# Two-layer transformer decoder step with retention, window and memory attention

A Trainium2 kernel in Tile, and a series of changes to it. Each change is traced through the code, then its result is given.

The activations `X` stay in SBUF as eight chunks of 128 features by 320 tokens, 256 of the prompt and 64 of the samples. Weights and cached inputs come in 174 groups through the three `stage` slots; `split` turns each weight group into a rounded part `hi` and a remainder `lo`, and `gemm2` adds three matmuls per chunk into `mm` banks before it calls `evac` on them. In the window attention `w1` makes masked softmax rows, `w2f` transposes them and `w3` multiplies by the values, and `slot` spreads these three steps between the weight products. They share five `w2` slots in SBUF and four `at` banks in PSUM. No semaphore is written by hand: accesses are ordered by their order in the code, and a tile waits for a slot until the last reader of an earlier tile of its tag is done.

## The inputs

The reference program's inputs, by name, type and shape:

~~~text
x_prompt: float32 [1, 256, 1024]
x_sample: float32 [8, 8, 1024]
state_ret: float32 [1, 8, 4, 128, 256]
cache_win_k: float32 [1, 8, 128, 4, 64]
cache_win_v: float32 [1, 8, 128, 4, 64]
cache_mem_k: float32 [2, 8, 256, 4, 256]
cache_mem_v: float32 [2, 8, 256, 4, 256]
mem_prompt: float32 [1, 256, 1024]
g_mix: float32 [2, 1024]
w_in_e: float32 [1, 1024, 5120]
sgu_ln_g: float32 [1, 1024]
sgu_ln_b: float32 [1, 1024]
w_spatial: float32 [1, 4, 128, 128]
b_spatial: float32 [1, 4, 128]
w_out_e: float32 [1, 2048, 1024]
w_qkv_o: float32 [1, 1024, 1536]
b_qkv_o: float32 [1, 1536]
sinks: float32 [1, 16]
w_out_o: float32 [1, 1024, 1024]
b_out_o: float32 [1, 1024]
g_cross: float32 [2, 1024]
g_mem: float32 [2, 1024]
w_mq: float32 [2, 1024, 1024]
w_mk: float32 [2, 1024, 1024]
w_mv: float32 [2, 1024, 1024]
w_mo: float32 [2, 1024, 1024]
g_ffn: float32 [2, 1024]
w_up: float32 [2, 1024, 4096]
w_down: float32 [2, 4096, 1024]
g_final: float32 [1024]
~~~

## The kernel

This version passes the check below. Parts that the changes do not touch are left out, as marked.

~~~python
from contextlib import ExitStack
import numpy as np
import concourse.bass as bass
import concourse.tile as tile
from concourse import mybir
from concourse._compat import with_exitstack
F32 = mybir.dt.float32
F32R = mybir.dt.float32r
I32 = mybir.dt.int32
AF = mybir.ActivationFunctionType
ALU = mybir.AluOpType
AXX = mybir.AxisListType.X
PSUM = bass.MemoryType.PSUM
P = 128
NT = 320
NPR = 256
KC = 8
EPS = 1e-6
GC = 0.7978845608028654
GA = 0.044715
NGROUPS = 174
NEG = -1.0e30
W2 = 5
CV = {}
_o = 0
for _n, _w in (("g_mix0", 8), ("g_cross0", 8), ("g_ffn0", 8), ("g_mix1", 8), ("g_cross1", 8), ("g_ffn1", 8),
               ("g_final", 8), ("g_mem0", 8), ("g_mem1", 8), ("b_qk", 10), ("b_out", 8), ("sink_s", 1),
               ("sink_p", 16), ("zeta", 4), ("zeta_s", 4), ("kmask", 8)):
    CV[_n] = (_o, _w)
    _o += _w
CVW = _o
CE = {}
_o = 0
for _n, _w in (("cos", 320), ("sin", 320), ("dec", 512), ("xi", 512), ("xi_s", 256),
               ("wt", 512), ("wd_s", 256), ("bs", 4 * 136)):
    CE[_n] = (_o, _w)
    _o += _w
CEW = _o
CSW = max(CEW, 3072)
CO = {}
_o = 0
for _n, _w in (("cos", 320), ("sin", 320), ("m1", 256), ("ms_c", 128), ("ms_n", 512), ("bv", 256)):
    CO[_n] = (_o, _w)
    _o += _w
COW = _o
@with_exitstack
def decoder_step(ctx: ExitStack, tc: tile.TileContext, d, plan):
    nc = tc.nc
    V, A, G, T, S = nc.vector, nc.scalar, nc.gpsimd, nc.tensor, nc.sync
    pool = ctx.enter_context(tc.tile_pool(name="sb", bufs=1))
    pmm = ctx.enter_context(tc.tile_pool(name="pmm", bufs=1, space=PSUM))
    cnt = [0]
    def sb(shape, tag, bufs=1, dt=F32):
        cnt[0] += 1
        return pool.tile(list(shape), dt, tag=tag, bufs=bufs, name=f"{tag}_{cnt[0]}")
    def bank(kind="mm"):
        cnt[0] += 1
        return pmm.tile([P, 512], F32, tag=kind, bufs=4, name=f"{kind}_{cnt[0]}")
    X = sb([P, KC, NT], "X")
    cv = sb([P, CVW], "cv")
    ident = sb([P, P], "ident")
    ones = sb([P, P], "ones")
    ssq = sb([P, 384], "ssq")
    rsM = sb([P, 2], "rsM")
    RBM = sb([P, NPR], "RBM")
    def cvc(name, i=0, n=1):
        o = CV[name][0] + i
        return cv[:, o:o + n]
    A.dma_start(cv, d["cv"])
    A.dma_start(ident, d["ident"])
    for c in range(0, KC, 2):
        S.dma_start(X[:, c:c + 2].rearrange("p c t -> p (c t)"), d["x"][:, c * NT:(c + 2) * NT])
    V.memset(ones, 1.0)
    G.memset(ssq, 0.0)
    nsink = sb([P, 17], "nsink")
    def nxt(key):
        i = len(plan)
        plan.append(key)
        t = sb([P, 2048], "stage", 3)
        S.dma_start(t, d["ws"][i])
        return t
    def split(st):
        out = []
        for hf in range(2):
            src = st[:, hf * 1024:(hf + 1) * 1024]
            hi = sb([P, 1024], "whi", 4, F32R)
            lo = sb([P, 1024], "wlo", 4, F32R)
            A.activation(hi, src, AF.Copy)
            V.tensor_tensor(lo, src, hi.bitcast(F32), op=ALU.subtract)
            out.append((hi, lo))
        return out
    def gemm2(key, ah, al, n, evac, k0=0, nk=KC):
        hl = split(nxt(key))
        npair = KC // nk
        for pr in range(npair):
            ps = [bank(), bank()]
            for k in range(nk):
                for oc in range(2):
                    o = k * 256 * npair + (2 * pr + oc) * P
                    hi, lo = hl[o // 1024]
                    o %= 1024
                    T.matmul(ps[oc][:, :n], hi[:, o:o + P], ah[:, k0 + k, :n], start=(k == 0), stop=False)
                    T.matmul(ps[oc][:, :n], hi[:, o:o + P], al[:, k0 + k, :n], start=False, stop=False)
                    T.matmul(ps[oc][:, :n], lo[:, o:o + P], ah[:, k0 + k, :n], start=False, stop=(k == nk - 1))
            if npair == 1:
                evac(ps)
            else:
                evac(ps, pr)
    def gemm_tok(keys, ah, al, stk, nw, evac, mid=None):
        nt = 2 if stk is None else 3
        ps = [bank() for _ in range(nt)]
        kper = 2048 // nw
        k = 0
        for key in keys:
            hl = split(nxt(key))
            for kk in range(kper):
                hi, lo = hl[kk * nw // 1024]
                o = (kk * nw) % 1024
                f, l = (k == 0), (k == KC - 1)
                for tb in range(2):
                    c = slice(tb * P, (tb + 1) * P)
                    T.matmul(ps[tb][:, :nw], ah[:, k, c], hi[:, o:o + nw], start=f, stop=False)
                    T.matmul(ps[tb][:, :nw], ah[:, k, c], lo[:, o:o + nw], start=False, stop=False)
                    T.matmul(ps[tb][:, :nw], al[:, k, c], hi[:, o:o + nw], start=False, stop=l)
                if nt == 3:
                    T.matmul(ps[2][:, :nw], stk[:, k, :], hi[:, o:o + nw], start=f, stop=False)
                    T.matmul(ps[2][:, :nw], stk[:, k, :], lo[:, o:o + nw], start=False, stop=l)
                k += 1
            if mid is not None and k < KC:
                mid()
        evac(ps)
    def rsqrt_into(y, t, shape):
# ... lines 133 to 135 left out
        for _ in range(3):
            V.tensor_tensor(u, y, y, op=ALU.mult)
            V.scalar_tensor_tensor(u, u, -0.5, t, op0=ALU.mult, op1=ALU.mult)
            V.scalar_tensor_tensor(y, u, 1.5, y, op0=ALU.add, op1=ALU.mult)
    def rstd_of(sq, nb, y, RB, ncol):
        ps = bank("at")
        for j in range(nb):
            T.matmul(ps[:, j:j + 1], sq[:, j * P:(j + 1) * P], ones[:, 0:1], start=True, stop=True)
        t = sb([P, nb], "nw_t", 2)
        V.tensor_scalar(t, ps[:, :nb], 1.0 / 1024.0, EPS, op0=ALU.mult, op1=ALU.add)
        rsqrt_into(y, t, [P, nb])
        dg = sb([P, 512], "w2", W2)
        pb = bank("at")
        for j in range(nb):
            w = min(P, ncol - j * P)
            V.tensor_scalar(dg[:w, j * P:j * P + w], ident[:w, :w], y[:w, j:j + 1], None, op0=ALU.mult)
            T.matmul(pb[:, j * P:j * P + w], ones[:w, :], dg[:w, j * P:j * P + w], start=True, stop=True)
        if RB is not None:
            A.activation(RB, pb[:, :ncol], AF.Copy)
        return pb
    class Norm:
        def __init__(self, gname):
            self.g = gname
        def square(self, c, first):
            if c == 0:
                A.activation(ssq[:, :NT], X[:, c], AF.Square)
                return
            t = sb([P, NT], "sqt", 2)
            if first and c % 2:
                V.tensor_tensor(t, X[:, c], X[:, c], op=ALU.mult)
            else:
                A.activation(t, X[:, c], AF.Square)
            e = V if c == KC - 1 else G
            e.tensor_tensor(ssq[:, :NT], ssq[:, :NT], t, op=ALU.add)
# ... lines 170 to 179 left out
        def finish(self, dup=False):
            if dup:
                G.tensor_copy(ssq[:, NT:384], ssq[:, NPR:NT])
            self.rs = sb([P, 3], "rs", 2)
            self.RB = sb([P, NT], "RB", 2)
            rstd_of(ssq, 3, self.rs, self.RB, NT)
# ... lines 186 to 207 left out
    def run(tasks):
        for t in tasks:
            t()
    zt = [None]
    def new_z():
        zt[0] = sb([P, 2080], "Z")
        G.memset(zt[0], 0.0)
# ... lines 215 to 220 left out
    class Mem:
# ... lines 222 to 245 left out
        def mk(self, g):
            if g == 0:
                self.mkT = sb([P, 2048], "k8a").rearrange("p (c t) -> p c t", c=KC)
            def evac(ps):
                for i in range(2):
                    V.tensor_tensor(self.mkT[:, 2 * g + i], ps[i][:, :NPR], RBM, op=ALU.mult)
            gemm2(("w_mk", self.l, g), self.mh, self.ml, NPR, evac)
            if g == 3:
                out("mem_k", self.l, self.mkT.rearrange("p c m -> p (c m)"))
        def mv(self, b, mid=None):
            if b == 0:
                self.MV = sb([P, 2048], "k8b").rearrange("p (c t) -> p c t", c=2)
            def evac(ps):
                for mc in range(2):
                    A.activation(self.MV[:, mc, b * 512:(b + 1) * 512], ps[mc], AF.Copy, scale=rsM[:, mc:mc + 1])
            gemm_tok([("w_mv", self.l, b, 0), ("w_mv", self.l, b, 1)], self.mh, self.ml, None, 512, evac, mid)
            if b == 1:
                out("mem_v", self.l, self.MV.rearrange("p c m -> p (c m)"))
    class Cross:
        SC = 1.0 / 16.0
        def __init__(self, l, nm, mem, nxt_norm):
            self.l, self.nm, self.mem, self.nn = l, nm, mem, nxt_norm
            self.ss, self.pp, self.sm, self.rr = {}, {}, {}, {}
# ... lines 269 to 275 left out
        def mq(self, g):
            def evac(ps):
                for i in range(2):
                    c = 2 * g + i
                    for bg in range(2):
                        o = NPR + bg * 32
                        V.tensor_tensor(zdiag(c, bg),
                                        ps[i][:, o:o + 32].rearrange("p (b t) -> p b t", b=4),
                                        self.nm.RB[:, o:o + 32].rearrange("p (b t) -> p b t", b=4), op=ALU.mult)
                    V.tensor_tensor(self.QP[:, c], ps[i][:, :NPR], self.nm.RB[:, :NPR], op=ALU.mult)
            gemm2(("w_mq", self.l, g), self.nm.h, self.nm.l, NT, evac)
        def kc(self, hp, b):
            if b == 0:
                self.ss[hp] = bank("at")
# ... lines 290 to 331 left out
        def s2(self, n, hp):
# ... lines 333 to 337 left out
            A.activation(self.PT[:, 2 * hp:2 * hp + 2, :, n * P:(n + 1) * P],
                         tp.rearrange("p (h c q) -> p h c q", h=2, c=2), AF.Copy)
        def vc(self, hp, b):
            if b == 0:
                self.ss[hp] = bank("at")
# ... lines 343 to 353 left out
        def pv(self, hp):
# ... lines 355 to 357 left out
            for h2 in range(2):
                h = 2 * hp + h2
                for dc in range(2):
# ... lines 361 to 368 left out
                    V.tensor_tensor(self.OL[:, c], po[:, :NT], self.OH[:, c].bitcast(F32), op=ALU.subtract)
        def mo(self, kh, g):
            nn = self.nn if kh == 1 else None
            gemm2(("w_mo", self.l, kh, g), self.OH, self.OL, NT,
                  lambda ps, pr: resid(ps, 4 * g + 2 * pr, nn), k0=4 * kh, nk=4)
    def cross(l, nm, mem, nn, ahead):
        c = Cross(l, nm, mem, nn)
        c.start()
# ... lines 377 to 405 left out
        else:
# ... lines 407 to 419 left out
            c.s2(1, 0)
            mem.mk(3)
            c.sample_tr(1)
            c.s1(0, 1)
            c.s1(1, 1)
            c.vc(0, 0)
            c.vc(0, 1)
            mem.mv(0, lambda: (c.s2(0, 1), c.vc(0, 2), c.s2(1, 1)))
            c.vc(0, 3)
            mem.mv(1, lambda: c.vc(1, 0))
        c.pv(0)
        if ahead:
            c.vc(1, 0)
        c.vc(1, 1)
        c.mo(0, 0)
        c.vc(1, 2)
        c.vc(1, 3)
        c.mo(0, 1)
        c.pv(1)
        c.mo(1, 0)
        c.mo(1, 1)
        nn.finish()
    def mlp(l, nm, nn, hook=None):
        HQ = {}
        def up(q):
            hh = sb([P, KC, NT], "HH", 2, F32R)
            hl = sb([P, KC, NT], "HL", 2, F32R)
            HQ[q] = (hh, hl)
            for g in range(4):
                def evac(ps, g=g):
                    for i in range(2):
                        c = 2 * g + i
                        t = sb([P, NT], "t0", 2)
                        V.scalar_tensor_tensor(t, ps[i][:, :NT], 0.0, nm.RB, op0=ALU.max, op1=ALU.mult)
                        s = sb([P, NT], "t1", 3)
                        A.activation(s, t, AF.Square)
                        A.activation(hh[:, c], s, AF.Copy)
                        V.tensor_tensor(hl[:, c], s, hh[:, c].bitcast(F32), op=ALU.subtract)
                gemm2(("w_up", l, q * 4 + g), nm.h, nm.l, NT, evac)
        def down(q):
            hh, hl = HQ.pop(q)
            for g in range(4):
                gemm2(("w_down", l, q, g), hh, hl, NT, lambda ps, g=g: resid(ps, 2 * g, nn if q == 3 else None))
        up(0)
        up(1)
        down(0)
        up(2)
        down(1)
        up(3)
        down(2)
        down(3)
    nm = Norm("g_mix0")
    for c in range(KC):
        nm.chunk(c, sq=False)
        nm.square(c, True)
    nm.finish(dup=True)
    ce = sb([P, CSW], "cst")[:, :CEW]
    def cec(name, i=0, n=None):
        o, w = CE[name]
        return ce[:, o + i:o + (w if n is None else i + n)]
    lngb = sb([P, KC, NT], "HH", 2).rearrange("p a c -> p (a c)")[:, :2048]
    XS = sb([P, KC, NT], "HL", 2, F32R).rearrange("p a c -> p (a c)")[:, :1024]
    XS = stacked(nm, XS.rearrange("p (k c) -> p k c", k=KC))
    cs4 = sb([P, 1024], "k4")
    ctr, strr = cs4[:, 0:NT], cs4[:, NT:2 * NT]
    QK = sb([P, 3200], "k10")[:, :2560].rearrange("p (c t) -> p c t", c=8)
    Qf, Kf = QK[:, 0:4], QK[:, 4:8]
    V.tensor_scalar(nsink, cv[:, CV["sink_s"][0]:CV["sink_s"][0] + 17], -1.0, None, op0=ALU.mult)
    A.dma_start(ce[:, :640], d["ce"][:, :640])
    V.tensor_tensor(ctr, cec("cos"), nm.RB, op=ALU.mult)
    V.tensor_tensor(strr, cec("sin"), nm.RB, op=ALU.mult)
    for qk in range(2):
        for g in range(2):
            def evac(ps, qk=qk, g=g):
                for i in range(2):
                    sw = sb([P, NT], "t0", 2)
                    A.activation(sw[0:64], ps[i][64:128, :NT], AF.Copy)
                    A.activation(sw[64:128], ps[i][0:64, :NT], AF.Copy)
                    a = sb([P, NT], "t1", 3)
                    V.tensor_tensor(a, ps[i][:, :NT], ctr, op=ALU.mult)
                    G.tensor_tensor(sw, sw, strr, op=ALU.mult)
                    V.tensor_tensor(QK[:, qk * 4 + 2 * g + i], a, sw, op=ALU.add)
            gemm2(("w_in", "fm", 2048 + qk * 512 + g * 256), nm.h, nm.l, NT, evac)
            if qk == 0 and g == 0:
                S.dma_start(ce[:, 640:], d["ce"][:, 640:])
                S.dma_start(lngb, d["lngb"])
                lngb = lngb.rearrange("p (a c) -> p a c", a=2)
    wt = cec("wt").rearrange("p (g t) -> p g t", g=4)
    wts = cec("wd_s")[:64].rearrange("p (g t) -> p g t", g=4)
    decs = cec("wd_s")[64:128]
    G.affine_select(out=wt, in_=wt, pattern=[[0, 4], [1, P]], compare_op=ALU.is_ge, fill=0.0,
                    base=0, channel_multiplier=-1)
    G.affine_select(out=wts, in_=wts, pattern=[[0, 4], [1, 64]], compare_op=ALU.is_ge, fill=0.0,
                    base=0, channel_multiplier=-1)
    new_z()
    va = sb([P, KC, NT], "HH", 2).rearrange("p a c -> p (a c)")
    vr = sb([P, KC, NT], "HL", 2).rearrange("p a c -> p (a c)")
    kb8 = sb([P, 2048], "k8b")
    VA = [va[:, 0:1024], va[:, 1024:2048], kb8[:64, 0:1024]]
    VR = [vr[:, 0:1024], vr[:, 1024:2048], kb8[64:128, 0:1024]]
    decay = [1.0 - 2.0 ** (-5.0 - h) for h in range(4)]
    ka8 = sb([P, 2048], "k8a")
    scT = [ka8[:, 0:512], ka8[:, 512:1024]]
    scS = kb8[64:128, 1024:1280]
    kz = [ka8[:, 1024:1536], ka8[:, 1536:2048], kb8[64:128, 1280:1792]]
    qxi = cec("xi").rearrange("p (h t) -> p h t", h=4)
    def ret_scores():
        for n in range(2):
            sp = bank("at")
            for h in range(4):
                c = slice(n * P, (n + 1) * P)
                T.matmul(sp[:, h * P:(h + 1) * P], Kf[:, h, c], Qf[:, h, c], start=True, stop=True)
            V.tensor_tensor(scT[n], sp, cec("dec"), op=ALU.mult)
        sp = bank("at")
        for h in range(4):
            T.matmul(sp[64:128, h * 64:(h + 1) * 64], Kf[:, h, NPR:NT], Qf[:, h, NPR:NT], start=True, stop=True)
        V.tensor_tensor(scS, sp[64:128, :256], decs, op=ALU.mult)
        G.tensor_tensor(qxi, Qf[:, :, P:2 * P], qxi, op=ALU.mult)
        xis = cec("xi_s").rearrange("p (h t) -> p h t", h=4)
        for h in range(4):
            for bg in range(2):
# ... lines 541 to 543 left out
    def ret_kz():
        for n in range(3):
            r = slice(0, P) if n < 2 else slice(64, P)
            o = n * P if n < 2 else NT - P
            tp = bank("at")
            for h in range(4):
                T.transpose(tp[:, h * P:(h + 1) * P], Kf[:, h, o:o + P], ident)
            for h in range(4):
                V.tensor_scalar(kz[n][:, h * P:(h + 1) * P], tp[r, h * P:(h + 1) * P],
# ... lines 553 to 555 left out
        def evac(ps, blk=blk):
            for tb in range(3):
                w = P if tb < 2 else 64
                z = sb([P, 512], "w2", W2)
                if tb < 2:
                    A.activation(z, ps[tb], AF.Copy, scale=nm.rs[:, tb:tb + 1])
                else:
                    fs = fold_sample(ps[2], 512, False)
                    V.tensor_scalar(z[:64], fs, nm.rs[:64, 2:3], None, op0=ALU.mult)
                p = sb([P, 512], "w2", W2)
                A.activation(p[:w], z[:w], AF.Square)
                V.scalar_tensor_tensor(p[:w], p[:w], 1.0 / GA, z[:w], op0=ALU.add, op1=ALU.mult)
                A.activation(p[:w], p[:w], AF.Tanh, scale=GC * GA)
                o = VA[tb][:, blk * 512:(blk + 1) * 512]
                V.scalar_tensor_tensor(o, p[:w], 1.0, z[:w], op0=ALU.add, op1=ALU.mult)
                V.bn_stats(stats[:w, tb, blk], o)
# ... lines 572 to 592 left out
        def evac(ps, blk=blk):
            cs = slice(blk * 512, (blk + 1) * 512)
            for tb in range(2):
                A.activation(VR[tb][:, cs], ps[tb], AF.Copy, scale=nm.rs[:, tb:tb + 1])
            fs = fold_sample(ps[2], 512, True)
            V.tensor_scalar(VR[2][:, cs], fs, nm.rs[64:128, 2:3], None, op0=ALU.mult)
        gemm_tok([("w_in", "tok", 3072 + blk * 512, kh) for kh in range(2)], nm.h, nm.l, XS, 512, evac,
                 mid=(layer_norm if blk == 0 else None))
    ON = [None]
    ST = sb([P, 1024], "k4").rearrange("p (h e) -> p h e", h=4)
    po_t, oo_t = {}, {}
    def ret_o(n, hp):
# ... lines 605 to 612 left out
        ret_rms([po[:, 0:256], po[:, 256:512]], (n, hp))
    def ret_rms(parts, key):
        k = len(parts)
        ssx = sb([P, 2], "e_ss", 3)
# ... lines 617 to 704 left out
    for g in range(4):
        def evac(ps, g=g):
            for i in range(2):
# ... lines 708 to 713 left out
                A.activation(p, p, AF.Tanh, scale=GC * GA)
                mp = bank("at")
                for tb in range(2):
                    T.matmul(mp[:, tb * P:(tb + 1) * P], VA[tb][:, c * P:(c + 1) * P], wt[:, g], start=True, stop=True)
# ... lines 718 to 728 left out
                V.tensor_tensor(ALl[:, c], z, AHh[:, c].bitcast(F32), op=ALU.subtract)
        gemm2(("w_in", "fm", g * 256), nm.h, nm.l, NT, evac)
        step()
    for g in range(4):
        gemm2(("w_out_e", 0, g), AHh, ALl, NT, lambda ps, g=g: resid(ps, 2 * g, None))
        step()
    while side:
        step()
    BH = sb([P, KC, NT], "HH", 2, F32R)
    BL = sb([P, KC, NT], "HL", 2, F32R)
    for g in range(4):
        def evac(ps, g=g):
            for i in range(2):
                c = 2 * g + i
                z = sb([P, NT], "t0", 2)
                V.tensor_tensor(z, ps[i][:, :NT], nm.RB, op=ALU.mult)
                p = sb([P, NT], "t1", 3)
                A.activation(p, z, AF.Tanh, scale=0.5)
                V.scalar_tensor_tensor(z, p, 1.0, z, op0=ALU.add, op1=ALU.mult)
                V.scalar_tensor_tensor(z, z, 0.5, ON[0][:, c], op0=ALU.mult, op1=ALU.mult)
                A.activation(BH[:, c], z, AF.Copy)
                V.tensor_tensor(BL[:, c], z, BH[:, c].bitcast(F32), op=ALU.subtract)
        gemm2(("w_in", "fm", 4096 + g * 256), nm.h, nm.l, NT, evac)
    mem0 = Mem(0)
    mem0.prep()
    nc0 = Norm("g_cross0")
    for g in range(4):
        gemm2(("w_out_e", 1, g), BH, BL, NT, lambda ps, g=g: resid(ps, 2 * g, nc0))
    nc0.finish()
    nf = Norm("g_ffn0")
    cross(0, nc0, mem0, nf, False)
    nm = Norm("g_mix1")
    mlp(0, nf, nm)
    nm.finish(dup=True)
    cst1 = sb([P, CSW], "cst")
    co = cst1[:, :COW]
    A.dma_start(co, d["co"])
    def coc(name):
        o, w = CO[name]
        return co[:, o:o + w]
    XS = stacked(nm, sb([P, KC, P], "k4", 1, F32R))
    QA = sb([P, 3200], "k10").rearrange("p (c t) -> p c t", c=10)
    QAv = QA.rearrange("p (g f) t -> p g f t", f=2)
    cosw, sinw = coc("cos"), coc("sin")
    m1 = coc("m1")
    VW = cst1[:, COW:COW + 768].rearrange("p (b c) -> p b c", b=3)
    bv = coc("bv")
    khl = sb([P, 2, 4, 256], "k8b", 1, F32R)
    def qk_group(g):
        def evac(ps):
            za = sb([P, NT], "t0", 2)
            zb = sb([P, NT], "t0", 2)
            V.tensor_tensor(za, ps[0][:, :NT], nm.RB, op=ALU.mult)
            V.tensor_tensor(zb, ps[1][:, :NT], nm.RB, op=ALU.mult)
            ba, bb = cvc("b_qk", 2 * g), cvc("b_qk", 2 * g + 1)
            p = sb([P, NT], "t1", 3)
            q = sb([P, NT], "t1", 3)
            V.scalar_tensor_tensor(p, za, ba, cosw, op0=ALU.add, op1=ALU.mult)
            V.scalar_tensor_tensor(q, zb, bb, sinw, op0=ALU.add, op1=ALU.mult)
            G.tensor_tensor(QA[:, 2 * g], p, q, op=ALU.subtract)
            p = sb([P, NT], "t1", 3)
            q = sb([P, NT], "t1", 3)
            V.scalar_tensor_tensor(p, za, ba, sinw, op0=ALU.add, op1=ALU.mult)
            V.scalar_tensor_tensor(q, zb, bb, cosw, op0=ALU.add, op1=ALU.mult)
            G.tensor_tensor(QA[:, 2 * g + 1], p, q, op=ALU.add)
        gemm2(("w_qkv", g), nm.h, nm.l, NT, evac)
    def hilo(src, w):
        hi = sb([P, 512], "w2", W2, F32R)[:, :w]
        lo = sb([P, 512], "w2", W2, F32R)[:, :w]
        if len(src.shape) == 3:
            hi = hi.rearrange("p (g t) -> p g t", g=src.shape[1])
            lo = lo.rearrange("p (g t) -> p g t", g=src.shape[1])
        A.activation(hi, src, AF.Copy)
        V.tensor_tensor(lo, src, hi.bitcast(F32), op=ALU.subtract)
        return hi.bitcast(F32), lo.bitcast(F32)
    def stack_k():
        for f in range(2):
            hl = hilo(QA[:, 8 + f, :NPR], NPR)
            for kv in range(4):
                r = slice(32 * kv, 32 * kv + 32)
                for x in range(2):
                    for du in range(2):
                        q = (f + 2 * du) * 32
                        if du:
                            V.tensor_copy(khl[q:q + 32, x, kv], hl[x][r])
                        else:
                            A.activation(khl[q:q + 32, x, kv], hl[x][r], AF.Copy)
    sq_t = {}
    def stack_q(gp):
        sq = sb([P, 2080], "Z", 1, F32R)[:, :2048].rearrange("p (k g t) -> p k g t", k=4, g=2)
        for f in range(2):
            hl = hilo(QAv[:, 2 * gp:2 * gp + 2, f, :NPR], 512)
            for kv in range(4):
                r = slice(32 * kv, 32 * kv + 32)
                for x in range(2):
                    q = (f + 2 * x) * 32
                    if x:
                        V.tensor_copy(sq[q:q + 32, kv], hl[x][r])
                    else:
                        A.activation(sq[q:q + 32, kv], hl[x][r], AF.Copy)
        sq_t[gp] = sq
    isc = 0.125
    OH = sb([P, KC, NT], "HH", 2, F32R)
    OL = sb([P, KC, NT], "HL", 2, F32R)
# ... lines 833 to 856 left out
    us, up_, uo = {}, {}, {}
    def w1(u):
        n, gp, pr, kv = units[u]
        heads = [(k, g) for k in ((2 * pr, 2 * pr + 1) if n == 0 else (kv,)) for g in range(2)]
        nh = len(heads)
        kw = 512 // nh
        s = sb([P, 512], "w2", W2).rearrange("p (h k) -> p h k", k=kw)
        mx = sb([P, nh], "w_mx", 4)
        msk = m1[:, P:256] if n == 0 else m1
        for j, (k, g) in enumerate(heads):
            if j % 2 == 0:
                sp = bank("at")
            o = (j % 2) * 256
            for x in range(2):
                T.matmul(sp[:, o:o + 256], sq_t[gp][:, k, g, n * P:(n + 1) * P], khl[:, x, k],
                         start=(x == 0), stop=(x == 1))
            V.tensor_tensor_reduce(out=s[:, j], in0=sp[:, o:o + kw], in1=msk, op0=ALU.add, op1=ALU.max,
                                   scale=1.0, scalar=NEG, accum_out=mx[:, j:j + 1])
        sums = sb([P, nh], "w_sm", 4)
        if n == 0:
            for i in range(2):
                i0 = CV["sink_p"][0] - CV["sink_s"][0] + (2 * pr + i) * 4 + 2 * gp
                sink_softmax(s[:, 2 * i:2 * i + 2], 2, mx[:, 2 * i:2 * i + 2], nsink[:, i0:i0 + 2],
                             cvc("sink_p", (2 * pr + i) * 4 + 2 * gp, 2), sums[:, 2 * i:2 * i + 2], True)
        else:
            i0 = CV["sink_p"][0] - CV["sink_s"][0] + kv * 4 + 2 * gp
            sink_softmax(s, 2, mx, nsink[:, i0:i0 + 2], cvc("sink_p", kv * 4 + 2 * gp, 2), sums, True)
        us[u] = s
    def w2f(u):
        n, gp, pr, kv = units[u]
        s = us.pop(u)
        tp = bank("at")
        pt = sb([P, 512], "w2", W2)
        for j in range(4):
            if n == 0:
                T.transpose(tp[:, j * P:(j + 1) * P], s[:, j], ident)
            else:
                T.transpose(tp[:, j * P:(j + 1) * P], s[:, j % 2, (j // 2) * P:(j // 2 + 1) * P], ident)
        A.activation(pt, tp, AF.Copy)
        up_[u] = pt
    def w3(u):
        n, gp, pr, kv = units[u]
        pt = up_.pop(u)
        first = n == 0 or kv % 2 == 0
        if first:
            uo[n, gp, pr] = bank("at")
        po = uo[n, gp, pr]
        for i in range(2):
            k = 2 * pr + i if n == 0 else kv
            ro = slice((k % 2) * 64, (k % 2) * 64 + 64)
            kb = 0 if n == 0 else i
            T.matmul(po[ro, :256], VW[:, kb, k * 64:(k + 1) * 64], pt[:, i * 256:(i + 1) * 256],
                     start=(n == 0 or i == 0), stop=(n == 0 or i == 1))
        if n == 0 or kv % 2 == 1:
            src = po[:, :256].rearrange("p (g q) -> p g q", g=2)
            c0 = pr * 4 + 2 * gp
            oh = OH[:, c0:c0 + 2, n * P:(n + 1) * P]
            A.activation(oh, src, AF.Copy)
            V.tensor_tensor(OL[:, c0:c0 + 2, n * P:(n + 1) * P], src, oh.bitcast(F32), op=ALU.subtract)
    sm_ = {}
    def ws_prep():
        qb = sb([P, KC, NT], "XH").rearrange("p a c -> p (a c)")[:, :2048]
        qb = qb.rearrange("p (f b k x) -> p f b k x", f=2, b=8, k=4)
        G.memset(qb, 0.0)
        for f in range(2):
            for kv in range(4):
                r = slice(32 * kv, 32 * kv + 32)
                G.tensor_copy(qb[r, f, :, kv].rearrange("p b (g t) -> p b g t", g=4),
                              QAv[r, 0:4, f, NPR:NT].rearrange("p g (b t) -> p b g t", b=8))
        xl = sb([P, KC, NT], "XL").rearrange("p a c -> p (a c)")
        sm_["qb"] = qb
        sm_["sw"] = xl[:, :1536].rearrange("p (b k) -> p b k", b=8)
        sm_["ptc"] = xl[:, 1536:2560].rearrange("p (b k) -> p b k", b=8)
        sm_["ptn"] = sb([P, 1024], "k4")[64:128].rearrange("p (b k) -> p b k", b=8)
    def ws_scores(half):
        qb, sw = sm_["qb"], sm_["sw"]
        if half == 0:
            sm_["kt"] = nxt(("wk",)).rearrange("p (f b s) -> p f b s", f=2, b=8)
            G.dma_start(d["wk_s"], sm_["kt"][:, :, :, 8:P])
        kt = sm_["kt"]
        msn = coc("ms_n").rearrange("p (b k) -> p b k", b=8)
        msc = coc("ms_c")
        for bp in range(2 * half, 2 * half + 2):
            sp = bank("at")
            for b2 in range(2):
                b = 2 * bp + b2
                for f in range(2):
                    lq = qb[:, f, b].rearrange("p k x -> p (k x)")
                    T.matmul(sp[:, b2 * 192:b2 * 192 + P], lq, kt[:, f, b], start=(f == 0), stop=(f == 1))
                for f in range(2):
                    lq = qb[:, f, b].rearrange("p k x -> p (k x)")
                    T.matmul(sp[:, b2 * 192 + P:b2 * 192 + 192], lq, QAv[:, 4, f, NPR:NT], start=(f == 0), stop=(f == 1))
            spv = sp[:, :384].rearrange("p (b k) -> p b k", b=2)
            V.tensor_tensor(sw[:, 2 * bp:2 * bp + 2, 0:P], spv[:, :, 0:P],
                            msc.unsqueeze(1).to_broadcast([P, 2, P]), op=ALU.add)
            V.tensor_tensor(sw[:, 2 * bp:2 * bp + 2, P:192], spv[:, :, P:192], msn[:, 2 * bp:2 * bp + 2], op=ALU.add)
        mx = sb([P, 4], "w_mx", 4)
        sums = sb([P, 4], "w_sm", 4)
        s = sw[:, 4 * half:4 * half + 4]
        V.tensor_reduce(mx, s, axis=AXX, op=ALU.max)
        sink_softmax(s, 4, mx, nsink[:, 0:1], cvc("sink_s"), sums, False)
    def ws_tr(q4):
        sw, ptc, ptn = sm_["sw"], sm_["ptc"], sm_["ptn"]
        tp = bank("at")
        tn = bank("at")
        for j in range(4):
            b = q4 * 4 + j
            T.transpose(tp[:, j * P:(j + 1) * P], sw[:, b, 0:P], ident)
            T.transpose(tn[:, j * P:(j + 1) * P], sw[:, b, 64:192], ident)
        A.activation(ptc[:, q4 * 4:q4 * 4 + 4], tp.rearrange("p (b x) -> p b x", b=4), AF.Copy)
        V.tensor_copy(ptn[:, q4 * 4:q4 * 4 + 4], tn[64:128].rearrange("p (b x) -> p b x", b=4))
    def ws_pv():
        ptc, ptn = sm_["ptc"], sm_["ptn"]
        vt = nxt(("wv",)).rearrange("p (b c) -> p b c", b=8)
        G.dma_start(d["wv_s"], vt[8:P])
        for pr in range(2):
            po = bank("at")
            for b in range(8):
                o = po[:, b * 64:(b + 1) * 64]
# ... lines 976 to 986 left out
    def evac(ps):
        for tb in range(2):
            V.scalar_tensor_tensor(VW[:, tb], ps[tb][:, :256], nm.rs[:, tb:tb + 1], bv, op0=ALU.mult, op1=ALU.add)
        fs = fold_sample(ps[2], 256, True)
        V.scalar_tensor_tensor(VW[64:128, 2], fs, nm.rs[64:128, 2:3], bv[64:128], op0=ALU.mult, op1=ALU.add)
    qk_group(0)
    stack_k()
    qk_group(1)
    gemm_tok([("w_qkv", 5)], nm.h, nm.l, XS, 256, evac)
    stack_q(0)
    G.dma_start(d["wk_p"], QA[:, 8:10, P:2 * P])
    G.dma_start(d["wk_n"], QA[:, 8:10, NPR:NT])
    G.dma_start(d["wv_p"], VW[:, 1])
    G.dma_start(d["wv_n"], VW[64:128, 2])
    mem1 = Mem(1)
    def slot(i):
        for u in (2 * i - 4, 2 * i - 3):
            if 0 <= u < 12:
                w3(u)
        for u in (2 * i - 2, 2 * i - 1):
            if 0 <= u < 12:
                w2f(u)
        for u in (2 * i, 2 * i + 1):
            if u < 12:
                w1(u)
    qk_group(2)
    slot(0)
    qk_group(3)
    slot(1)
    mem1.prep()
    mem1.mk(0)
    ws_prep()
    slot(2)
    stack_q(1)
    mem1.mk(1)
    slot(3)
    mem1.mk(2)
    slot(4)
    mem1.mk(3)
    slot(5)
    ws_scores(0)
    mem1.mv(0, lambda: (slot(6), ws_scores(1)))
    slot(7)
    ws_tr(0)
    mem1.mv(1, lambda: (ws_tr(1), ws_pv()))
    new_z()
    nc1 = Norm("g_cross1")
    for g in range(4):
        gemm2(("w_out_o", g), OH, OL, NT, lambda ps, g=g: resid(ps, 2 * g, nc1, "b_out"))
    nc1.finish()
    nf = Norm("g_ffn1")
    cross(1, nc1, mem1, nf, True)
    class Final:
        def chunk(self, c):
            if c == 0:
                self.Y = sb([P, 3200], "k10")[:, :2560].rearrange("p (c t) -> p c t", c=8)
                self.ps = bank("at")
            t = sb([P, NT], "sqt", 2)
            A.activation(t, X[:, c], AF.Square)
            T.matmul(self.ps[:, :NT], ones, t, start=(c == 0), stop=(c == KC - 1))
            A.activation(self.Y[:, c], X[:, c], AF.Copy, scale=cvc("g_final", c))
    fin = Final()
    mlp(1, nf, fin)
    t = sb([P, NT], "t0", 2)
    V.tensor_scalar(t, fin.ps[:, :NT], 1.0 / 1024.0, EPS, op0=ALU.mult, op1=ALU.add)
    r = sb([P, NT], "t1", 3)
    u = sb([P, NT], "t1", 3)
    V.tensor_scalar(u.bitcast(I32), t.bitcast(I32), 1, None, op0=ALU.logical_shift_right)
    V.tensor_scalar(r.bitcast(I32), u.bitcast(I32), -1.0, float(0x5F3759DF), op0=ALU.mult, op1=ALU.add)
    for _ in range(3):
        V.tensor_tensor(u, r, r, op=ALU.mult)
        V.scalar_tensor_tensor(u, u, -0.5, t, op0=ALU.mult, op1=ALU.mult)
        V.scalar_tensor_tensor(r, u, 1.5, r, op0=ALU.add, op1=ALU.mult)
    for c in range(0, KC, 2):
        V.tensor_tensor(fin.Y[:, c:c + 2], fin.Y[:, c:c + 2], r.unsqueeze(1).to_broadcast([P, 2, NT]), op=ALU.mult)
        S.dma_start(d["y"][:, c * NT:(c + 2) * NT], fin.Y[:, c:c + 2].rearrange("p c t -> p (c t)"))
def _fm(x):
    n, dm = x.shape
    return np.ascontiguousarray(x.T.reshape(dm // P, P, n).transpose(1, 0, 2))
def _vec(g):
    return g.reshape(-1, P).T
def _rope(half, base, pos):
    inv = (np.float64(base) ** (-(np.arange(half, dtype=np.float32) / np.float32(half)).astype(np.float64))).astype(np.float32)
    ang = (pos.astype(np.float32)[:, None] * inv[None, :]).astype(np.float32).astype(np.float64)
    return np.cos(ang).T, np.sin(ang).T
def _consts():
    f = np.float32
    pos = np.concatenate([np.arange(256), np.tile(2048 + np.arange(8), 8)])
    c, s = _rope(64, 10000.0, pos)
    ce = {"cos": np.concatenate([c, c]), "sin": np.concatenate([-s, s])}
    c, s = _rope(32, 150000.0, pos)
    co = {"cos": np.tile(c, (4, 1)), "sin": np.tile(s, (4, 1))}
# ... lines 1079 to 1082 left out
    dec = np.where(df >= 0, gam[:, None, None] ** np.maximum(df, 0)[None], 0.0) * ks
    ce["dec"] = dec.transpose(1, 0, 2).reshape(128, 512)
    t8 = np.arange(8)
    d8 = t8[None, :] - t8[:, None]
    dec8 = np.where(d8 >= 0, gam[:, None, None] ** np.maximum(d8, 0)[None], 0.0) * ks
    ds = np.zeros((128, 4, 64))
    for b in range(8):
        ds[b * 8:b * 8 + 8, :, b * 8:b * 8 + 8] = dec8.transpose(1, 0, 2)
    ce["dec_s"] = ds.reshape(128, 256)[:64]
    xi = gam[:, None] ** (i + 1.0)[None]
    ce["xi"] = np.tile(xi.reshape(1, 512), (128, 1))
    xs = np.tile(gam[:, None] ** (t8 + 1.0)[None], (1, 8))
    ce["xi_s"] = np.tile(xs.reshape(1, 256), (128, 1))
    zeta = (gam[None] ** (127.0 - i)[:, None]) * ks
    zs = np.zeros((128, 4))
    zs[64:] = np.tile(gam[None] ** (7.0 - t8)[:, None], (8, 1)) * ks
# ... lines 1099 to 1110 left out
    co["ms_n"] = mn.reshape(128, 512)
    return {n: v.astype(f) for n, v in ce.items()}, {n: v.astype(f) for n, v in co.items()}, \
        zeta.astype(f), zs.astype(f), km.astype(f)
def _qkv_cols():
# ... lines 1115 to 1123 left out
def _out_rows():
    d64 = np.arange(64)
    return np.concatenate([((2 * pr + k2) * 4 + g) * 64 + d64 for pr in range(2) for g in range(4) for k2 in range(2)])
def _pack(plan, a):
    ws = np.empty((len(plan), P, 2048), np.float32)
    qkv = a["w_qkv_o"][0][:, _qkv_cols()]
    woo = a["w_out_o"][0][_out_rows()]
    def fm2(w, g):
        return w[:, g * 256:(g + 1) * 256].reshape(8, P, 256).transpose(1, 0, 2).reshape(P, 2048)
    def tok(w, c0, kh):
        return w[kh * 512:(kh + 1) * 512, c0:c0 + 512].reshape(4, P, 512).transpose(1, 0, 2).reshape(P, 2048)
    for i, key in enumerate(plan):
# ... lines 1136 to 1159 left out
        elif n == "vc":
            _, l, hp, b = key
            t = a["cache_mem_v"][l][b::4, :, 2 * hp:2 * hp + 2]
            r = t.reshape(2, 2, P, 2, 256).transpose(2, 3, 0, 1, 4).reshape(P, 2048)
        elif n == "state":
            r = a["state_ret"][0][key[1]::4].transpose(2, 0, 1, 3).reshape(P, 2048)
        elif n == "wk":
            r = a["cache_win_k"][0].reshape(8, P, 4, 2, 32).transpose(2, 4, 3, 0, 1).reshape(P, 2048)
        elif n == "wv":
            r = a["cache_win_v"][0].transpose(1, 0, 2, 3).reshape(P, 2048)
        ws[i] = r
    return ws
def kernel(**inputs):
    import concourse.bacc as bacc
    from concourse.bass_utils import run_bass_kernel_spmd
    a = {n: np.asarray(v) for n, v in inputs.items()}
    f = np.float32
    ce, co, zeta, zs, km = _consts()
    wsp = a["w_spatial"][0]
    ce["wt"] = wsp.transpose(2, 0, 1).reshape(P, 512)
    w8 = np.zeros((P, 4, 64), f)
    for b in range(8):
        w8[b * 8:b * 8 + 8, :, b * 8:b * 8 + 8] = wsp[:, :8, :8].transpose(2, 0, 1)
    w8[64:] = ce.pop("dec_s").reshape(64, 4, 64)
    ce["wd_s"] = w8.reshape(P, 256)
    bsp = a["b_spatial"][0]
    ce["bs"] = np.tile(np.concatenate([bsp, bsp[:, :8]], 1).reshape(1, -1), (P, 1))
    cols = _qkv_cols()
    bq = a["b_qkv_o"][0]
    co["bv"] = np.tile(bq[1280:][None], (P, 1))
    sk = a["sinks"][0]
    cv = {"b_qk": _vec(bq[cols[:1280]]), "b_out": _vec(a["b_out_o"][0]), "g_final": _vec(a["g_final"]),
          "sink_s": np.repeat(sk, 8)[:, None], "sink_p": np.tile(sk[None], (P, 1)),
          "zeta": zeta, "zeta_s": zs, "kmask": km}
    for l in range(2):
        for n in ("g_mix", "g_cross", "g_ffn", "g_mem"):
            cv[f"{n}{l}"] = _vec(a[n][l])
    x = np.concatenate([a["x_prompt"][0], a["x_sample"].reshape(64, 1024)])
    arrays = {
        "x": _fm(x).reshape(P, KC * NT),
        "cv": np.concatenate([cv[n] for n in CV], 1),
        "ce": np.concatenate([ce[n] for n in CE], 1),
        "co": np.concatenate([co[n] for n in CO], 1),
        "ident": np.eye(P, dtype=f),
        "lngb": np.tile(np.concatenate([a["sgu_ln_g"][0], a["sgu_ln_b"][0]])[None], (P, 1)),
    }
    arrays = {n: np.ascontiguousarray(v, f) for n, v in arrays.items()}
    outs = {"y": (P, KC * NT), "mem_k": (2, P, 2048), "mem_v": (2, P, 2048), "ret_p": (P, 1024),
            "ret_s": (8, P, 1024), "sgu_v": (64, 1024), "wk_p": (P, 2, P), "wk_n": (P, 2, 64),
            "wv_p": (P, 256), "wv_n": (64, 256), "wk_s": (P, 2, 8, 120), "wv_s": (120, 8, 256)}
    nc = bacc.Bacc("TRN2", target_bir_lowering=False, num_devices=1)
    d = {n: nc.dram_tensor(n, v.shape, F32, kind="ExternalInput").ap() for n, v in arrays.items()}
    d["ws"] = nc.dram_tensor("ws", (NGROUPS, P, 2048), F32, kind="ExternalInput").ap()
    for n, s in outs.items():
        d[n] = nc.dram_tensor("o_" + n, s, F32, kind="ExternalOutput").ap()
    plan = []
    with tile.TileContext(nc) as tc:
        decoder_step(tc, d, plan)
    assert len(plan) == NGROUPS, len(plan)
    arrays["ws"] = _pack(plan, a)
    res = run_bass_kernel_spmd(nc, [arrays], core_ids=[0]).results[0]
    o = {n: np.asarray(res["o_" + n]).reshape(s) for n, s in outs.items()}
    y = o["y"].reshape(P, KC, NT).transpose(2, 1, 0).reshape(NT, 1024)
    mk = o["mem_k"].reshape(2, P, KC, 256).transpose(0, 3, 2, 1).reshape(2, 1, 256, 4, 256)
    mv = o["mem_v"].reshape(2, P, 2, 1024).transpose(0, 2, 1, 3).reshape(2, 1, 256, 4, 256)
    rp = o["ret_p"].reshape(P, 4, 256).transpose(1, 0, 2)[None, None]
    rs = o["ret_s"].reshape(8, P, 4, 256).transpose(0, 2, 1, 3)[None]
    sv = o["sgu_v"].reshape(1, 8, 8, 4, 256)
    def unrot(t):
        n = t.shape[2]
        return t.reshape(4, 32, 2, n).transpose(3, 0, 2, 1).reshape(n, 4, 64)
    wkp = unrot(o["wk_p"])[None, None]
    wvp = o["wv_p"].reshape(1, 1, P, 4, 64)
    wks = np.empty((1, 8, P, 4, 64), f)
# ... lines 1234 to 1238 left out
    c = np.ascontiguousarray
    return (c(y[:256])[None], c(y[256:]).reshape(8, 8, 1024), c(mk), c(mv), c(rp), c(rs), c(sv), c(wkp), c(wvp), wks, wvs)
~~~

## The check

Each version is built for the chip and then run in the instruction-level simulator with its race detector on. The run must end, and the outputs must be finite and agree with the reference within bounds. A version can fail by a data race (a PSUM bank conflict among them), a semaphore race, a deadlock, NaN or inf, wrong values, a read of memory that it has not written, or a refusal by the build. The simulator fills memory that was never written with NaN and refuses most reads of bytes that still belong to an earlier tile. Tile gives a tile its slot at its first write; tiles of one tag take their slots in the order in which the code first writes them, while other ready work may be reordered; a deadlock over slots is found when the kernel is built.

## Change 1, to the kernel above

~~~diff
--- before.py
+++ after.py
@@ -485,9 +485,6 @@
     QK = sb([P, 3200], "k10")[:, :2560].rearrange("p (c t) -> p c t", c=8)
     Qf, Kf = QK[:, 0:4], QK[:, 4:8]
     V.tensor_scalar(nsink, cv[:, CV["sink_s"][0]:CV["sink_s"][0] + 17], -1.0, None, op0=ALU.mult)
-    A.dma_start(ce[:, :640], d["ce"][:, :640])
-    V.tensor_tensor(ctr, cec("cos"), nm.RB, op=ALU.mult)
-    V.tensor_tensor(strr, cec("sin"), nm.RB, op=ALU.mult)
     for qk in range(2):
         for g in range(2):
             def evac(ps, qk=qk, g=g):
@@ -501,9 +498,11 @@
                     V.tensor_tensor(QK[:, qk * 4 + 2 * g + i], a, sw, op=ALU.add)
             gemm2(("w_in", "fm", 2048 + qk * 512 + g * 256), nm.h, nm.l, NT, evac)
             if qk == 0 and g == 0:
-                S.dma_start(ce[:, 640:], d["ce"][:, 640:])
+                S.dma_start(ce, d["ce"])
                 S.dma_start(lngb, d["lngb"])
                 lngb = lngb.rearrange("p (a c) -> p a c", a=2)
+                V.tensor_tensor(ctr, cec("cos"), nm.RB, op=ALU.mult)
+                V.tensor_tensor(strr, cec("sin"), nm.RB, op=ALU.mult)
     wt = cec("wt").rearrange("p (g t) -> p g t", g=4)
     wts = cec("wd_s")[:64].rearrange("p (g t) -> p g t", g=4)
     decs = cec("wd_s")[64:128]
~~~

The change replaces the early partial load of `ce` with one full load after the first `gemm2` call of the QK loop, and moves the multiplies that fill `ctr` and `strr` to that place. Two things are to be checked: whether every read of `ctr` and `strr` in `evac` follows the writes that fill them, and whether the single load of `ce` covers every column that `cec` later hands out.

With all eight chunks in one pass, `gemm2` calls `evac(ps)` before it returns, so the callback's instructions stand inside the call. This `evac` issues `V.tensor_tensor(a, ps[i][:, :NT], ctr, op=ALU.mult)` and `G.tensor_tensor(sw, sw, strr, op=ALU.mult)` for `i` 0 and 1. The multiplies that fill `ctr` and `strr` now stand under `if qk == 0 and g == 0:`, after that call. Between `cs4 = sb([P, 1024], "k4")` and the loop stand only views, the `QK` tile and the `nsink` instruction. The first of the four groups therefore reads 320 columns of `ctr` and 320 of `strr` that nothing has written. Dependencies follow the order of the code, so the later writes are held behind these reads.

`ce` has 320 + 320 + 512 + 512 + 256 + 512 + 256 + 544 = 3232 columns. `S.dma_start(ce, d["ce"])` writes all of them, ahead of both multiplies, so this place holds.

The first group's `evac` still reads unwritten bytes of `cs4`. On a chip too, `QK` chunks 0 and 1 would be built from stray bytes.

Verdict: it reads memory that it has not written, or goes out of bounds.

Result: the version read memory that it had not written, or went out of bounds.

~~~text
RuntimeError: Attempt to read data for sbuf tensor k4_28_152 (id: 31) accessed memory that's uninitialized
~~~

## Change 2, to the kernel above

~~~diff
--- before.py
+++ after.py
@@ -1016,17 +1016,17 @@
     mem1.prep()
     mem1.mk(0)
     ws_prep()
-    slot(2)
+    run([lambda: w1(4), lambda: w1(5), lambda: w2f(2), lambda: w2f(3), lambda: w3(0), lambda: w3(1)])
     stack_q(1)
     mem1.mk(1)
-    slot(3)
+    run([lambda: w1(6), lambda: w1(7), lambda: w2f(4), lambda: w2f(5), lambda: w3(2), lambda: w3(3)])
     mem1.mk(2)
-    slot(4)
+    run([lambda: w1(8), lambda: w1(9), lambda: w2f(6), lambda: w2f(7), lambda: w3(4), lambda: w3(5)])
     mem1.mk(3)
-    slot(5)
+    run([lambda: w1(10), lambda: w1(11), lambda: w2f(8), lambda: w2f(9), lambda: w3(6), lambda: w3(7)])
     ws_scores(0)
-    mem1.mv(0, lambda: (slot(6), ws_scores(1)))
-    slot(7)
+    mem1.mv(0, lambda: (w2f(10), w2f(11), w3(8), w3(9), ws_scores(1)))
+    run([lambda: w3(10), lambda: w3(11)])
     ws_tr(0)
     mem1.mv(1, lambda: (ws_tr(1), ws_pv()))
     new_z()
~~~

The change replaces the `slot` calls from `slot(2)` onward with explicit calls that issue `w1` first, then `w2f`, then `w3`. Two things are to be checked: whether every `us` and `up_` entry exists when `w2f` or `w3` pops it, and whether each new `w2` tile, with `W2` slots, can take its slot from a tile whose last reader does not itself wait for the new tile.

`w1(u)` stores `us[u]`, `w2f(u)` pops it and stores `up_[u]`, and `w3(u)` pops that. `slot(1)` leaves `us` 2 and 3 and `up_` 0 and 1. Each later step pops what the step before it stored, down to `w3(11)`, so every entry exists.

An `s` holds its `w2` slot from `w1` to `w2f`, a `pt` from `w2f` to `w3`. At `stack_q(1)`, `s` of units 4 and 5 and `pt` of units 2 and 3 await readers: four of `W2 = 5` slots. In `hilo`, `hi` takes the fifth, and `V.tensor_tensor(lo, src, hi.bitcast(F32), op=ALU.subtract)` needs a sixth.

The awaited readers, `w2f(4)`, `w2f(5)`, `w3(2)` and `w3(3)`, write `tp` or `po` from `bank("at")`. They stand behind `w1(6)`, whose `sp` has that tag and must be written first. Units 0 to 5 precede `sq_t[1]`, so they are the six of `gp` 0, and `w1(6)` reads `sq_t[1]`, which is filled from `lo`. `lo` waits for a reader, the reader for `sp`, `sp` for `lo`: the build deadlocks.

Verdict: it deadlocks.

Result: the version deadlocked.

~~~text
DeadlockException: Deadlock detected!
Tile w2_1097_7006 (needed by I-7008, InstTensorTensor from kernel.py::802) is waiting for a slot of tag 'w2' of pool 'sb' (bufs=5); all of that tag's slots are held by w2_1077_6938, w2_1083_6959, w2_1090_6981, w2_1092_6988, w2_1096_7005.
Tile Z_1230_7792 (needed by I-7793, InstMemset from kernel.py::214) is waiting for a slot of tag 'Z' of pool 'sb' (bufs=1); all of that tag's slots are held by Z_1095_7004.
Tile k8b_1186_7486 (needed by I-7617, InstActivation from kernel.py::260) is waiting for a slot of tag 'k8b' of pool 'sb' (bufs=1); all of that tag's slots are held by k8b_942_6183.
Tile stage_1259_8010 (needed by I-8011, InstDMACopy from kernel.py::80) is waiting for a slot of tag 'stage' of pool 'sb' (bufs=3); all of that tag's slots are held by stage_1179_7444, stage_1222_7686, stage_1250_7938.
[cut]
~~~

## Change 3, to the kernel above

~~~diff
--- before.py
+++ after.py
@@ -485,9 +485,6 @@
     QK = sb([P, 3200], "k10")[:, :2560].rearrange("p (c t) -> p c t", c=8)
     Qf, Kf = QK[:, 0:4], QK[:, 4:8]
     V.tensor_scalar(nsink, cv[:, CV["sink_s"][0]:CV["sink_s"][0] + 17], -1.0, None, op0=ALU.mult)
-    A.dma_start(ce[:, :640], d["ce"][:, :640])
-    V.tensor_tensor(ctr, cec("cos"), nm.RB, op=ALU.mult)
-    V.tensor_tensor(strr, cec("sin"), nm.RB, op=ALU.mult)
     for qk in range(2):
         for g in range(2):
             def evac(ps, qk=qk, g=g):
@@ -501,9 +498,11 @@
                     V.tensor_tensor(QK[:, qk * 4 + 2 * g + i], a, sw, op=ALU.add)
             gemm2(("w_in", "fm", 2048 + qk * 512 + g * 256), nm.h, nm.l, NT, evac)
             if qk == 0 and g == 0:
-                S.dma_start(ce[:, 640:], d["ce"][:, 640:])
+                S.dma_start(ce, d["ce"])
                 S.dma_start(lngb, d["lngb"])
                 lngb = lngb.rearrange("p (a c) -> p a c", a=2)
+                V.tensor_tensor(ctr, cec("cos"), nm.RB, op=ALU.mult)
+                V.tensor_tensor(strr, cec("sin"), nm.RB, op=ALU.mult)
     wt = cec("wt").rearrange("p (g t) -> p g t", g=4)
     wts = cec("wd_s")[:64].rearrange("p (g t) -> p g t", g=4)
     decs = cec("wd_s")[64:128]
@@ -999,34 +998,24 @@
     G.dma_start(d["wv_p"], VW[:, 1])
     G.dma_start(d["wv_n"], VW[64:128, 2])
     mem1 = Mem(1)
-    def slot(i):
-        for u in (2 * i - 4, 2 * i - 3):
-            if 0 <= u < 12:
-                w3(u)
-        for u in (2 * i - 2, 2 * i - 1):
-            if 0 <= u < 12:
-                w2f(u)
-        for u in (2 * i, 2 * i + 1):
-            if u < 12:
-                w1(u)
     qk_group(2)
-    slot(0)
+    run([lambda: w1(0), lambda: w1(1)])
     qk_group(3)
-    slot(1)
+    run([lambda: w1(2), lambda: w1(3), lambda: w2f(0), lambda: w2f(1)])
     mem1.prep()
     mem1.mk(0)
     ws_prep()
-    slot(2)
+    run([lambda: w1(4), lambda: w1(5), lambda: w2f(2), lambda: w2f(3), lambda: w3(0), lambda: w3(1)])
     stack_q(1)
     mem1.mk(1)
-    slot(3)
+    run([lambda: w1(6), lambda: w1(7), lambda: w2f(4), lambda: w2f(5), lambda: w3(2), lambda: w3(3)])
     mem1.mk(2)
-    slot(4)
+    run([lambda: w1(8), lambda: w1(9), lambda: w2f(6), lambda: w2f(7), lambda: w3(4), lambda: w3(5)])
     mem1.mk(3)
-    slot(5)
+    run([lambda: w1(10), lambda: w1(11), lambda: w2f(8), lambda: w2f(9), lambda: w3(6), lambda: w3(7)])
     ws_scores(0)
-    mem1.mv(0, lambda: (slot(6), ws_scores(1)))
-    slot(7)
+    mem1.mv(0, lambda: (w2f(10), w2f(11), w3(8), w3(9), ws_scores(1)))
+    run([lambda: w3(10), lambda: w3(11)])
     ws_tr(0)
     mem1.mv(1, lambda: (ws_tr(1), ws_pv()))
     new_z()
~~~

The change moves the `ce` load and the `ctr` and `strr` multiplies after the first QK `gemm2`, and replaces `slot` with explicit calls in the order `w1`, `w2f`, `w3`. Two things are to be checked: whether each `w2` tile's slot, among `W2`, is freed by readers that do not themselves wait for that tile, and whether `ctr` and `strr` are written before any `evac` reads them.

The list ahead of `stack_q(1)` issues `w1(4)`, `w1(5)`, `w2f(2)`, `w2f(3)`, `w3(0)` and `w3(1)`. After it, `s` of units 4 and 5 waits for `w2f` and `pt` of units 2 and 3 for `w3`: four `w2` tiles. `hi` in `hilo` is the fifth, so `lo` finds all `W2 = 5` slots taken.

The next list puts `w1(6)` and `w1(7)` ahead of `w2f(4)`, `w2f(5)`, `w3(2)` and `w3(3)`. All six write tiles from `bank("at")`, first written in code order. The `sp` of `w1(6)` leads, and its matmul reads `sq_t[1]`, since the six units before `stack_q(1)` are those of `gp` 0. `sq_t[1]` is filled from `lo`. So `lo` waits for a reader, the reader for `sp`, `sp` for `sq_t[1]`, and `sq_t[1]` for `lo`.

In the QK loop `gemm2` runs `evac` before it returns, and the multiplies into `ctr` and `strr` follow the first call. That `evac` reads both unwritten, a second fault. It shows only in a run, and the slot circle stops the build first.

Verdict: it deadlocks.

Result: the version deadlocked.

~~~text
DeadlockException: Deadlock detected!
Tile w2_1097_7005 (needed by I-7007, InstTensorTensor from kernel.py::801) is waiting for a slot of tag 'w2' of pool 'sb' (bufs=5); all of that tag's slots are held by w2_1077_6937, w2_1083_6958, w2_1090_6980, w2_1092_6987, w2_1096_7004.
Tile Z_1230_7791 (needed by I-7792, InstMemset from kernel.py::214) is waiting for a slot of tag 'Z' of pool 'sb' (bufs=1); all of that tag's slots are held by Z_1095_7003.
Tile k8b_1186_7485 (needed by I-7616, InstActivation from kernel.py::260) is waiting for a slot of tag 'k8b' of pool 'sb' (bufs=1); all of that tag's slots are held by k8b_942_6182.
Tile stage_1259_8009 (needed by I-8010, InstDMACopy from kernel.py::80) is waiting for a slot of tag 'stage' of pool 'sb' (bufs=3); all of that tag's slots are held by stage_1179_7443, stage_1222_7685, stage_1250_7937.
[cut]
~~~
